# SwiGLU scratch tiles in the expert phase: separate tags for the main path, the shared 2 KiB tag for the overflow paths

A Trainium2 kernel in Tile, reviewed for correctness before it was run.

## The reference

~~~python
import math
import jax, jax.numpy as jnp
from jax import lax
import numpy as np
D_MODEL = 1024
BATCH = 1
SEQ = 256
DEPTH = 1
CHUNK = 64
A_HEADS = 8
A_LATENT = 128
IDX_HEADS = 8
IDX_DIM = 64
TOPK_KEYS_MAX = 256
A_QBLOCK = 64
REL_BUCKETS = 32
REL_MAX_DIST = 128
SSM_D_INNER = 1024
SSM_HEADDIM = 64
SSM_HEADS = SSM_D_INNER // SSM_HEADDIM
SSM_GROUPS = 4
SSM_STATE = 128
SSM_CONV = 4
SSM_CONV_DIM = SSM_D_INNER + 2 * SSM_GROUPS * SSM_STATE
DT_MIN = 0.001
DT_MAX = 0.1
N_EXPERTS = 32
TOPK_EXPERTS = 4
D_FF_EXPERT = D_MODEL
SWIGLU_LIMIT = 7.0
SWIGLU_ALPHA = 1.702
MOE_BLOCK = 256
DEEPNORM_ALPHA = (2.0 * DEPTH) ** 0.25
DEEPNORM_BETA = (8.0 * DEPTH) ** -0.25
LN_EPS = 1e-5
IN_SPLITS = (A_HEADS * A_LATENT, A_LATENT, IDX_HEADS * IDX_DIM, IDX_DIM, IDX_HEADS,
             SSM_D_INNER, SSM_CONV_DIM, SSM_HEADS, D_MODEL, D_MODEL)
D_IN_PROJ = sum(IN_SPLITS)
kernel_name = "hybrid_dsa_ssd_moe_streaming_block"
def layer_norm(x, eps=LN_EPS):
    x32 = x.astype(jnp.float32)
    mu = jnp.mean(x32, -1, keepdims=True)
    var = jnp.mean(jnp.square(x32 - mu), -1, keepdims=True)
    return ((x32 - mu) * lax.rsqrt(var + eps)).astype(x.dtype)
def rms_norm(x, w, eps=LN_EPS):
    x32 = x.astype(jnp.float32)
    y = x32 * lax.rsqrt(jnp.mean(jnp.square(x32), -1, keepdims=True) + eps)
    return y.astype(x.dtype) * w
def t5_bucket(rel):
    half = REL_BUCKETS // 2
    max_exact = half // 2
    ret = (rel > 0).astype(jnp.int32) * half
    n = jnp.abs(rel)
    nf = jnp.maximum(n, 1).astype(jnp.float32)
    large = max_exact + (jnp.log(nf / max_exact) / math.log(REL_MAX_DIST / max_exact)
                         * (half - max_exact)).astype(jnp.int32)
    large = jnp.minimum(large, half - 1)
    return ret + jnp.where(n < max_exact, n, large)
def sparse_indexed_attention(q, kv, iq, ik, iw, rel_bias):
    bsz, seq = kv.shape[0], kv.shape[1]
    n_sel = min(TOPK_KEYS_MAX, seq // 4)
    n_blk = seq // A_QBLOCK
    key_chunk = jnp.arange(seq, dtype=jnp.int32) // CHUNK
    q_pos = jnp.arange(seq, dtype=jnp.int32).reshape(n_blk, A_QBLOCK)
    def blocks(a):
        return jnp.swapaxes(a.reshape(bsz, n_blk, A_QBLOCK, *a.shape[2:]), 0, 1)
    gather_keys = jax.vmap(lambda a, i: a[i])
    def one_block(args):
        qb, iqb, iwb, pos = args
        q_chunk = pos // CHUNK
        idx = jnp.einsum('bqhd,bsd->bqhs', iqb, ik) * IDX_DIM ** -0.5
        score = jnp.einsum('bqhs,bqh->bqs', jax.nn.relu(idx), iwb).astype(jnp.float32)
        admissible = key_chunk[None, :] <= q_chunk[:, None]
        score = jnp.where(admissible[None], score, -jnp.inf)
        _, sel = lax.top_k(score, n_sel)
        kv_sel = gather_keys(kv, sel)
        logits = jnp.einsum('bqhc,bqkc->bqhk', qb, kv_sel).astype(jnp.float32) * A_LATENT ** -0.5
        bias = rel_bias[t5_bucket(sel - pos[None, :, None])].astype(jnp.float32)
        logits = logits + jnp.transpose(bias, (0, 1, 3, 2))
        valid = (sel // CHUNK) <= q_chunk[None, :, None]
        logits = jnp.where(valid[:, :, None, :], logits, -jnp.inf)
        probs = jax.nn.softmax(logits, axis=-1).astype(kv.dtype)
        return jnp.einsum('bqhk,bqkc->bqhc', probs, kv_sel)
    out = lax.map(one_block, (blocks(q), blocks(iq), blocks(iw), q_pos))
    return jnp.swapaxes(out, 0, 1).reshape(bsz, seq, A_HEADS * A_LATENT)
def segsum(a):
    t = a.shape[-1]
    cs = jnp.cumsum(a, axis=-1)
    d = cs[..., :, None] - cs[..., None, :]
    return jnp.where(jnp.tril(jnp.ones((t, t), dtype=bool)), d, -jnp.inf)
def ssd_mixer(z, xbc, dt_raw, conv_w, conv_b, dt_bias, a_log, d_skip, norm_w):
    bsz, seq = xbc.shape[0], xbc.shape[1]
    n_ch = seq // CHUNK
    hpg = SSM_HEADS // SSM_GROUPS
    xbc = lax.conv_general_dilated(xbc, conv_w[:, None, :], window_strides=(1,),
                                   padding=((SSM_CONV - 1, 0),),
                                   dimension_numbers=('NWC', 'WIO', 'NWC'),
                                   feature_group_count=SSM_CONV_DIM) + conv_b
    xbc = jax.nn.silu(xbc)
    xs, bm, cm = jnp.split(xbc, [SSM_D_INNER, SSM_D_INNER + SSM_GROUPS * SSM_STATE], axis=-1)
    xs = xs.reshape(bsz, n_ch, CHUNK, SSM_GROUPS, hpg, SSM_HEADDIM)
    bm = bm.reshape(bsz, n_ch, CHUNK, SSM_GROUPS, SSM_STATE)
    cm = cm.reshape(bsz, n_ch, CHUNK, SSM_GROUPS, SSM_STATE)
    dt = jax.nn.softplus((dt_raw + dt_bias).astype(jnp.float32))
    a = -jnp.exp(a_log.astype(jnp.float32))
    dt = dt.reshape(bsz, n_ch, CHUNK, SSM_GROUPS, hpg)
    a_dt = jnp.transpose(dt * a.reshape(SSM_GROUPS, hpg), (0, 3, 4, 1, 2))
    xdt = xs * dt[..., None]
    a_cs = jnp.cumsum(a_dt, axis=-1)
    lmat = jnp.exp(segsum(a_dt))
    cb = jnp.einsum('bclgn,bcsgn->bcgls', cm, bm)
    y_diag = jnp.einsum('bcgls,bgrcls,bcsgrp->bclgrp', cb, lmat, xdt)
    decay_states = jnp.exp(a_cs[..., -1:] - a_cs)
    states = jnp.einsum('bclgn,bgrcl,bclgrp->bcgrpn', bm, decay_states, xdt)
    chunk_decay = jnp.exp(a_cs[..., -1])
    def step(h, inp):
        st, dec = inp
        return h * dec[..., None, None] + st, h
    h0 = jnp.zeros((bsz, SSM_GROUPS, hpg, SSM_HEADDIM, SSM_STATE), states.dtype)
    _, prev = lax.scan(step, h0, (jnp.swapaxes(states, 0, 1), jnp.moveaxis(chunk_decay, -1, 0)))
    prev = jnp.swapaxes(prev, 0, 1)
    y_off = jnp.einsum('bclgn,bcgrpn,bgrcl->bclgrp', cm, prev, jnp.exp(a_cs))
    y = y_diag + y_off + xs * d_skip.reshape(SSM_GROUPS, hpg)[:, :, None]
    y = y.reshape(bsz, seq, SSM_D_INNER) * jax.nn.silu(z)
    yg = y.reshape(bsz, seq, SSM_GROUPS, SSM_D_INNER // SSM_GROUPS).astype(jnp.float32)
    yg = yg * lax.rsqrt(jnp.mean(jnp.square(yg), -1, keepdims=True) + LN_EPS)
    return yg.reshape(bsz, seq, SSM_D_INNER).astype(z.dtype) * norm_w
def moe_ffn(u, w_router, b_router, w1, b1, w2, b2):
    bsz, seq, d = u.shape
    n_tok = bsz * seq
    n_asg = n_tok * TOPK_EXPERTS
    xt = u.reshape(n_tok, d)
    logits = (xt @ w_router + b_router).astype(jnp.float32)
    top_val, top_idx = lax.top_k(logits, TOPK_EXPERTS)
    gates = jax.nn.softmax(top_val, axis=-1).astype(u.dtype)
    e_flat = top_idx.reshape(n_asg)
    tok_flat = jnp.arange(n_asg, dtype=jnp.int32) // TOPK_EXPERTS
    g_flat = gates.reshape(n_asg)
    order = jnp.argsort(e_flat)
    e_sorted = e_flat[order]
    counts = jax.ops.segment_sum(jnp.ones((n_asg,), jnp.int32), e_flat, num_segments=N_EXPERTS)
    starts = jnp.cumsum(counts) - counts
    padded = (counts + MOE_BLOCK - 1) // MOE_BLOCK * MOE_BLOCK
    pends = jnp.cumsum(padded)
    pstarts = pends - padded
    dest = pstarts[e_sorted] + jnp.arange(n_asg, dtype=jnp.int32) - starts[e_sorted]
    n_blocks = n_asg // MOE_BLOCK + N_EXPERTS
    n_slots = n_blocks * MOE_BLOCK
    slot_tok = jnp.zeros((n_slots,), jnp.int32).at[dest].set(tok_flat[order])
    slot_gate = jnp.zeros((n_slots,), u.dtype).at[dest].set(g_flat[order])
    block_start = jnp.arange(n_blocks, dtype=jnp.int32) * MOE_BLOCK
    block_expert = jnp.minimum(jnp.sum(block_start[:, None] >= pends[None, :], axis=1), N_EXPERTS - 1)
    def expert_block(acc, inp):
        tok, g, e = inp
        h = xt[tok] @ w1[e] + b1[e]
        gate, up = h[:, :D_FF_EXPERT], h[:, D_FF_EXPERT:]
        gate = jnp.minimum(gate, SWIGLU_LIMIT)
        up = jnp.clip(up, -SWIGLU_LIMIT, SWIGLU_LIMIT)
        act = (up + 1.0) * gate * jax.nn.sigmoid(SWIGLU_ALPHA * gate)
        y = act @ w2[e] + b2[e]
        return acc.at[tok].add(y * g[:, None]), None
    acc, _ = lax.scan(expert_block, jnp.zeros((n_tok, d), xt.dtype),
                      (slot_tok.reshape(n_blocks, MOE_BLOCK), slot_gate.reshape(n_blocks, MOE_BLOCK),
                       block_expert))
    return acc.reshape(bsz, seq, d)
def setup_inputs(seed: int = 0) -> dict:
    key = jax.random.key(seed)
    ks = jax.random.split(key, 28)
    def nrm(k, shape, scale):
        return jax.random.normal(k, shape, jnp.float32) * scale
    u_dt = jax.random.uniform(ks[11], (DEPTH, SSM_HEADS), jnp.float32)
    dt0 = jnp.exp(u_dt * (math.log(DT_MAX) - math.log(DT_MIN)) + math.log(DT_MIN))
    return {
        'x': nrm(ks[0], (BATCH, SEQ, D_MODEL), 1.0),
        'c': nrm(ks[1], (BATCH, D_MODEL), 1.0),
        'w_mod': nrm(ks[2], (DEPTH, D_MODEL, 6 * D_MODEL), 0.5 * D_MODEL ** -0.5),
        'b_mod': nrm(ks[3], (DEPTH, 6 * D_MODEL), 0.02),
        'w_in': nrm(ks[4], (DEPTH, D_MODEL, D_IN_PROJ), D_MODEL ** -0.5),
        'kv_norm_w': 1.0 + nrm(ks[5], (DEPTH, A_LATENT), 0.1),
        'idx_k_norm_w': 1.0 + nrm(ks[6], (DEPTH, IDX_DIM), 0.1),
        'idx_k_norm_b': nrm(ks[7], (DEPTH, IDX_DIM), 0.02),
        'rel_bias': nrm(ks[8], (REL_BUCKETS, A_HEADS), 0.5),
        'conv_w': nrm(ks[9], (DEPTH, SSM_CONV, SSM_CONV_DIM), SSM_CONV ** -0.5),
        'conv_b': nrm(ks[10], (DEPTH, SSM_CONV_DIM), 0.02),
        'dt_bias': dt0 + jnp.log(-jnp.expm1(-dt0)),
        'a_log': jnp.log(jax.random.uniform(ks[12], (DEPTH, SSM_HEADS), jnp.float32, 1.0, 16.0)),
        'd_skip': 1.0 + nrm(ks[13], (DEPTH, SSM_HEADS), 0.1),
        'ssm_norm_w': 1.0 + nrm(ks[14], (DEPTH, SSM_D_INNER), 0.1),
        'w_proj_a': nrm(ks[15], (DEPTH, A_HEADS * A_LATENT, D_MODEL), (A_HEADS * A_LATENT) ** -0.5),
        'w_proj_b': nrm(ks[16], (DEPTH, SSM_D_INNER, D_MODEL), SSM_D_INNER ** -0.5),
        'w_out': nrm(ks[17], (DEPTH, D_MODEL, D_MODEL), DEEPNORM_BETA * D_MODEL ** -0.5),
        'ln1_g': 1.0 + nrm(ks[18], (DEPTH, D_MODEL), 0.1),
        'ln1_b': nrm(ks[19], (DEPTH, D_MODEL), 0.02),
        'w_router': nrm(ks[20], (DEPTH, D_MODEL, N_EXPERTS), D_MODEL ** -0.5),
        'b_router': nrm(ks[21], (DEPTH, N_EXPERTS), 0.01),
        'w1': nrm(ks[22], (DEPTH, N_EXPERTS, D_MODEL, 2 * D_FF_EXPERT), D_MODEL ** -0.5),
        'b1': nrm(ks[23], (DEPTH, N_EXPERTS, 2 * D_FF_EXPERT), 0.02),
        'w2': nrm(ks[24], (DEPTH, N_EXPERTS, D_FF_EXPERT, D_MODEL), DEEPNORM_BETA * D_FF_EXPERT ** -0.5),
        'b2': nrm(ks[25], (DEPTH, N_EXPERTS, D_MODEL), 0.02),
        'ln2_g': 1.0 + nrm(ks[26], (DEPTH, D_MODEL), 0.1),
        'ln2_b': nrm(ks[27], (DEPTH, D_MODEL), 0.02),
    }
def reference(x, c, w_mod, b_mod, w_in, kv_norm_w, idx_k_norm_w, idx_k_norm_b, rel_bias,
              conv_w, conv_b, dt_bias, a_log, d_skip, ssm_norm_w, w_proj_a, w_proj_b, w_out,
              ln1_g, ln1_b, w_router, b_router, w1, b1, w2, b2, ln2_g, ln2_b):
    bsz, seq, _ = x.shape
    split_at = np.cumsum(IN_SPLITS)[:-1].tolist()
    for l in range(DEPTH):
        mod = jax.nn.silu(c) @ w_mod[l] + b_mod[l]
        shift1, scale1, gate1, shift2, scale2, gate2 = [m[:, None, :] for m in jnp.split(mod, 6, axis=-1)]
        u = layer_norm(x) * (1.0 + scale1) + shift1
        proj = u @ w_in[l]
        q_a, kv_a, iq, ik, iw, z, xbc, dt_raw, g_a, g_b = jnp.split(proj, split_at, axis=-1)
        q_a = q_a.reshape(bsz, seq, A_HEADS, A_LATENT)
        kv_a = rms_norm(kv_a, kv_norm_w[l])
        iq = iq.reshape(bsz, seq, IDX_HEADS, IDX_DIM)
        ik = layer_norm(ik) * idx_k_norm_w[l] + idx_k_norm_b[l]
        iw = iw * IDX_HEADS ** -0.5
        o_a = sparse_indexed_attention(q_a, kv_a, iq, ik, iw, rel_bias)
        o_b = ssd_mixer(z, xbc, dt_raw, conv_w[l], conv_b[l], dt_bias[l], a_log[l],
                        d_skip[l], ssm_norm_w[l])
        merged = jax.nn.sigmoid(g_a) * (o_a @ w_proj_a[l]) + jax.nn.sigmoid(g_b) * (o_b @ w_proj_b[l])
        x = layer_norm(DEEPNORM_ALPHA * x + gate1 * (merged @ w_out[l])) * ln1_g[l] + ln1_b[l]
        u2 = layer_norm(x) * (1.0 + scale2) + shift2
        y = moe_ffn(u2, w_router[l], b_router[l], w1[l], b1[l], w2[l], b2[l])
        x = layer_norm(DEEPNORM_ALPHA * x + gate2 * y) * ln2_g[l] + ln2_b[l]
    return x
_drawn_inputs = setup_inputs
def setup_inputs(seed=0):
    import zlib
    import numpy as np
    out = dict(_drawn_inputs(seed))
    spreads = {}
    factors = {'b_mod': 4.306,
     'kv_norm_w': 8.0,
     'idx_k_norm_w': 8.0,
     'idx_k_norm_b': 8.0,
     'rel_bias': 7.255,
     'conv_b': 8.0,
     'd_skip': 8.0,
     'ssm_norm_w': 6.309,
     'ln1_b': 2.698,
     'b_router': 38.697,
     'b1': 26.738,
     'b2': 8.0,
     'ln2_b': 3.132}
    for name, (base, spread) in spreads.items():
        noise = np.random.default_rng([zlib.crc32(name.encode()), seed]).standard_normal(out[name].shape)
        drawn = base * np.exp(spread * noise) if base else spread * noise
        out[name] = __import__('jax').numpy.asarray(drawn.astype(out[name].dtype))
    for name, factor in factors.items():
        out[name] = (out[name] * factor).astype(out[name].dtype)
    return out
~~~

## The kernel before

This version deadlocked:

~~~text
DeadlockException: Deadlock detected!
Tile gu_3883 (needed by I-3864, BassTileConditionalBlock from kernel.py::1314) is waiting for a slot of tag 't2k' of pool 'moe' (bufs=4); only 2 of that tag's slots are held (by gu_3815, gu_3822), but this control-flow block can't start until as many are free as its body uses.
If the tiles on a line above must be live at the same time, raise bufs= for their tag or give some of them another tag.
  line 1516, in kernel: arrays = build(nc, inputs)
  line 1509, in build: with tile.TileContext(nc) as tc:
~~~

Parts that the change does not touch are left out, as marked.

~~~python
import math
from contextlib import ExitStack
import numpy as np
import concourse.bass as bass
import concourse.tile as tile
from concourse import mybir
from concourse._compat import with_exitstack
F32 = mybir.dt.float32
F32R = mybir.dt.float32r
BF = mybir.dt.bfloat16
I32 = mybir.dt.int32
AF = mybir.ActivationFunctionType
OP = mybir.AluOpType
AX = mybir.AxisListType
PSUM = bass.MemoryType.PSUM
P = 128
D = 1024
S = 256
KD = 8
NH = 8
NE = 32
EPS = 1e-5
SWIGLU_LIMIT = 7.0
SWIGLU_ALPHA = 1.702
ALPHA = 2.0 ** 0.25
BIG = 1e30
GONE = -3e38
C_Q, C_KV, C_IQ, C_IK, C_Z, C_XBC, C_DT, C_GA, C_GB = 0, 1024, 1152, 1664, 1736, 2760, 4808, 4824, 5848
UNIT = 2048
RING_A = 4
RING_B = 9
RING_C = 4
EARLY = 4
# ... lines 34 to 39 left out
DQ = 2
UG = (1, 3, 5)
SPL = 0
HW = {1: 2, 2: 2, 3: 2, 4: 6}
WARM = [0, 4, 16, 8, 1]
NA = 512
NB = 768
MARK = 0
MSB = (1, 3, 5, 6, 7)
MSZ = (0, 1, 2)
MSF = (1, 2, 3, 4, 5)
MSG = (0, 1, 2)
W512 = 5
M = 64
OVER = 128
FULL = M + OVER
LATE = 2
def shape_constants():
# ... lines 58 to 63 left out
    iota = np.tile(np.concatenate([p % 32 + 1, p % 64 + 1, p + 1]).astype(f32)[None, :], (P, 1))
# ... lines 65 to 81 left out
def kernel_body(ctx, tc, A, out, dbg=None):
# ... lines 83 to 86 left out
    V = nc.vector
    G = nc.gpsimd
    def dump(name, ap):
        if dbg is not None and (dbg is True or name in dbg):
            t = nc.dram_tensor("dbg_" + name, ap.shape, ap.dtype, kind="ExternalOutput").ap()
# ... lines 92 to 94 left out
    const = ctx.enter_context(tc.tile_pool(name="const", bufs=1))
    ring_a = ctx.enter_context(tc.tile_pool(name="ring_a", bufs=1))
    ring_b = ctx.enter_context(tc.tile_pool(name="ring_b", bufs=1))
    dram = ctx.enter_context(tc.tile_pool(name="dram", bufs=1, space=bass.MemoryType.DRAM))
    mstack = ExitStack()
    mgp = mstack.enter_context(tc.tile_pool(name="mgp", bufs=1, side="right"))
    fstack = ExitStack()
    fp = fstack.enter_context(tc.tile_pool(name="front", bufs=1))
    ps = fstack.enter_context(tc.tile_pool(name="fps", bufs=1, space=PSUM))
    def ring_tile():
        return ring_a.tile([P, UNIT], F32, name="wa", bufs=RING_A)
# ... lines 106 to 117 left out
    cst = const.tile([P, 672], F32, name="cst")
# ... lines 119 to 125 left out
    x_t = const.tile([P, 2, D], F32, name="x_t")
    n2 = const.tile([P, 2, D], F32, name="n2")
    modT = const.tile([P, 48], F32, name="modT")
    b1s = const.tile([96, 2048], BF, name="b1s")
    mod_d = dram.tile([3, 4, 512], F32, name="mod_d")
    epst = const.tile([P, 1], F32, name="epst")
    V.memset(epst, EPS)
    identb = const.tile([P, P], BF, name="identb")
    V.tensor_copy(identb, ident)
    zb = const.tile([P, P], BF, name="zb")
    G.memset(zb, 0.0)
    onesb = const.tile([P, P], BF, name="onesb")
# ... lines 138 to 140 left out
    def ln_stats(pool, src, n):
        nch = (n + 511) // 512
        st = pool.tile([P, nch, 6], F32, name="ln_st", bufs=2)
        for i in range(nch):
            V.bn_stats(out=st[:, i, :], in_=src[:, i * 512:min(n, (i + 1) * 512)])
        mv = pool.tile([P, 4], F32, name="ln_mv", bufs=4)
# ... lines 147 to 150 left out
    def b8f(nm, dt=F32):
        return ring_b.tile([P, UNIT], dt, name=nm, tag="wb", bufs=RING_B)
    def b8(nm, dt=F32):
        return b8f(nm, dt).rearrange("p (k s) -> p k s", k=KD)
    def w512(nm):
        return fp.tile([P, 512], F32, name=nm, tag="w512", bufs=W512)
    def w256(nm):
        return fp.tile([P, S], F32, name=nm, tag="w256", bufs=4)
    def pj():
        return ps.tile([P, 512], F32, name="pj", bufs=3)
    def pm():
        return ps.tile([P, 512], F32, name="pm", bufs=3)
    def ptr():
        return ps.tile([P, 512], F32, name="ptr", bufs=2)
    ones = fp.tile([P, P], F32, name="ones")
# ... lines 166 to 168 left out
    prmT = fp.tile([P, 104], F32, name="prmT")
    cT = fp.tile([P, KD], F32, name="cT")
# ... lines 171 to 174 left out
    def mod_bias(part):
        bm = fp.tile([P, 512], F32, name="bm")
# ... lines 177 to 184 left out
    def mod_step_v(part, k):
        w = mod_load(part, k)[:, 0, :]
        if k == 0:
            macc[part] = mgp.tile([P, UNIT], F32, name="macc%d" % part, tag="mgT%d" % part)
# ... lines 189 to 247 left out
    def after(ins, blk):
        tc.add_manual_dep(ins.ins, blk, mybir.DependencyInfo(mybir.DependencyClass.NoSync, mybir.DependencyReason.DATA),
# ... lines 250 to 261 left out
    def w_parts():
        return [mgp.tile([P, KD * P], F32R, name=nm, bufs=3) for nm in ("wh", "wl")]
# ... lines 264 to 268 left out
    def half_prod(t, h, parts, ns=(0, 1, 2)):
        wh, wl = parts
        for n, (w, u) in enumerate(((wh, uTh), (wh, uTl), (wl, uTh))):
            if n not in ns:
                continue
            for i in range(4):
                k = 4 * h + i
                for a in range(2):
                    mm(t[:, a * S:(a + 1) * S], lhsT=w[:, i, a * P:(a + 1) * P], rhs=u[:, k, :],
                       start=False, stop=(k == KD - 1 and n == 2), skip_group_check=True)
    xt = [pj(), pj(), pj(), pm()]
    for t in xt:
        mm(t, lhsT=zb, rhs=identb[:, None, :].to_broadcast([P, 4, P]), start=True, stop=False, skip_group_check=True)
    mwa = []
    for q in range(4):
# ... lines 284 to 325 left out
    dtb = fp.tile([P, 2], F32, name="dtb")
    relb = fp.tile([32, NH], F32, name="relb")
    t5 = b8f("t5")[0:32, 0:384]
    cst2 = fp.tile([P, 512], F32, name="cst2")
    cst3 = b8f("cst3")[:, 0:384]
    kvw = fp.tile([P, P], F32, name="kvw")
    ikw = fp.tile([P, 2, 64], F32, name="ikw")
    dskip = fp.tile([P, 8], F32, name="dskip")
# ... lines 334 to 396 left out
    macch = mgp.tile([P, UNIT], F32, name="macch", tag="mgT1")[:, 0:1024]
    for q in range(4):
# ... lines 399 to 412 left out
        if q == DQ:
            for i in range(2):
                mm(mph[32 * i:32 * i + 32, :], lhsT=ones[:, 0:32], rhs=macch[:, i * 512:(i + 1) * 512],
                   start=True, stop=False, skip_group_check=True)
        if q >= DQ:
            mod_half_step(mph, q, mwb[q], DQ)
# ... lines 419 to 455 left out
    def rel_bias():
        rps = pm()
        relw = fp.tile([32, P], F32, name="relw")
# ... lines 459 to 462 left out
        r_d = dram.tile([P, 8, 385], F32, name="r_d")
# ... lines 464 to 488 left out
    acol = fp.tile([P, 2], F32, name="acol")[96:112, :]
# ... lines 490 to 509 left out
    dtT = fp.tile([P, 2, 64], F32, name="dtT")
# ... lines 511 to 515 left out
    ncs = fp.tile([P, 2, 16], F32, name="ncs")
    suf = fp.tile([P, 16], F32, name="suf")
    c3 = fp.tile([96, 384], BF, name="c3")
    G.memset(c3, 0.0)
    sel3 = fp.tile([96, 16], BF, name="sel3")
# ... lines 521 to 523 left out
    mask3b = fp.tile([P, 384], BF, name="mask3b")
# ... lines 525 to 557 left out
    kvn = fp.tile([P, 2, P], F32, name="kvn")
    kvT = fp.tile([P, S], F32, name="kvT")
    ikT = fp.tile([P, S], F32, name="ikT")
    wq = fp.tile([P, 2, NH], F32, name="wq")
# ... lines 562 to 576 left out
    def b1_split():
# ... lines 578 to 584 left out
        b1_d = dram.tile([3, P, 512], BF, name="b1_d")
# ... lines 586 to 588 left out
    def kv_chain(tt):
# ... lines 590 to 592 left out
        st = fp.tile([P, 4], F32, name="kst", bufs=2)
# ... lines 594 to 605 left out
        ikx = fp.tile([P, 3, 64], F32, name="ikx")
# ... lines 607 to 625 left out
    def ssd_a(b):
        g = b // 2
        if b % 2 == 0:
            cb = fp.tile([P, 384], F32, name="cb", bufs=2)
# ... lines 630 to 634 left out
        for hh in range(2):
            h = 2 * b + hh
            r = pm()
            mm(r[:, 0:384], lhsT=identb, rhs=mask3b, start=True, stop=False, skip_group_check=True)
            mm(r[:, 0:384], lhsT=sel3[:, h:h + 1].to_broadcast([96, P]), rhs=c3, start=False, stop=True,
               skip_group_check=True)
            lm = fp.tile([P, 384], F32, name="lm", bufs=3)
# ... lines 642 to 645 left out
    def ssd_b(b):
        yps = ptr()
        for hh in range(2):
            h = 2 * b + hh
            lm = lms[h]
            o = yps[64 * hh:64 * hh + 64, 0:S]
            mm(o, lhsT=xdt[:, 0, h * 64:(h + 1) * 64], rhs=lm[:, 0:S], start=True, stop=False, skip_group_check=True)
            mm(o[:, P:S], lhsT=xdt[:, 1, h * 64:(h + 1) * 64], rhs=lm[:, S:S + P], start=False, stop=True,
               skip_group_check=True)
        V.scalar_tensor_tensor(yT[:, b, :], xs[:, b, :], dskip[:, b:b + 1], yps[:, 0:S], op0=OP.mult, op1=OP.add)
# ... lines 656 to 693 left out
    def idx_mm(tt):
        nk = (tt + 1) * P
        off = S - nk
        sco = fp.tile([P, S], F32, name="sco", bufs=2)[:, 0:nk]
# ... lines 698 to 712 left out
    def topk(tt):
        sco = scos[tt]
        m8 = fp.tile([P, 8], F32, name="m8", bufs=2)
# ... lines 716 to 766 left out
    def p_gate(cg, pr, mid=None):
        t = pair(slab(cg + pr * 256), mid)
        sg = w512("sg")
        act(sg, t, AF.Sigmoid)
        sgs[cg, pr] = sg
    mob = b8("mob")
    mgTh = mgp.tile([P, UNIT], F32R, name="mgTh", tag="mgT1").rearrange("p (k s) -> p k s", k=KD)
    mgTl = mgp.tile([P, UNIT], F32R, name="mgTl", tag="mgT2").rearrange("p (k s) -> p k s", k=KD)
    def p_merge(cg, pr):
# ... lines 776 to 780 left out
        for a in range(2):
            prod(t[:, a * S:(a + 1) * S], w[:, :, a * P:(a + 1) * P], xh, xl)
        sg = sgs[cg, pr]
        mo = flat(mob[:, 2 * pr:2 * pr + 2, :])
        if cg == C_GB:
            V.tensor_tensor(mo, sg, t, op=OP.mult)
        else:
            V.tensor_tensor(sg, sg, t, op=OP.mult)
            V.tensor_tensor(mo, mo, sg, op=OP.add)
            split(mo, flat(mgTh[:, 2 * pr:2 * pr + 2, :]), flat(mgTl[:, 2 * pr:2 * pr + 2, :]))
    PTs, lgs = {}, {}
    def att_a(tt, hg):
# ... lines 793 to 804 left out
        sm = fp.tile([P, 3, 4], F32, name="sm", bufs=2)
# ... lines 806 to 823 left out
    def att_c(tt):
        for hg in range(2):
            t = pm()
            for st in range(tt + 1):
                mm(t, lhsT=kvn[:, st, :], rhs=PTs[tt][:, st, hg * 4:(hg + 1) * 4, :], start=(st == 0), stop=(st == tt))
            hs, ts = slice(hg * 4, (hg + 1) * 4), slice(tt * P, (tt + 1) * P)
            split(t.rearrange("p (a b) -> p a b", a=4), oaTh[:, hs, ts], oaTl[:, hs, ts])
    ahg = [(1, 0), (1, 1), (1, 2), (1, 3), (0, 0), (0, 1)]
    att_a(*ahg[0])
# ... lines 833 to 867 left out
    NR = RING_A + RING_B + RING_C
    ring_i = [0]
    def ring2():
# ... lines 871 to 874 left out
        if EARLY + RING_A <= i < EARLY + RING_A + RING_C:
            return ring_c.tile([P, UNIT], F32, name="wc", bufs=RING_C)
# ... lines 877 to 912 left out
    wrm = lnp.tile([P, KD, NE], F32, name="wrm")
    nc.scalar.dma_start(wrt, A["w_router"][0].rearrange("(k p) e -> p k e", p=P))
    ws = rwt[:, 256:384].rearrange("p (j e) -> p j e", j=4)
    wsb = lnp.tile([P, 4, NE], F32, name="wsb")
    wv4 = rwt[:, 384:416].rearrange("p (j k) -> p j k", j=4)
    sc2 = const.tile([P, KD], F32, name="sc2")
# ... lines 919 to 970 left out
    ring_c = ctx.enter_context(tc.tile_pool(name="ring_c", bufs=1, reuse_waits="tile"))
    rstack = ExitStack()
    ps = rstack.enter_context(tc.tile_pool(name="ops", bufs=1, space=PSUM, reuse_waits="tile"))
    l36 = const.tile([P, 2, 36], F32, name="l36")
    mskb = const.tile([P, 2, NE], BF, name="mskb")
    rm8 = const.tile([P, 2, 8], F32, name="rm8")
    for j in range(4):
        G.memset(l36[:, :, 32 + j:33 + j], -(2.0 ** (100 + j)))
    po = [[ps.tile([P, 512], F32, name="po%d%d" % (tt, hf)) for hf in range(2)] for tt in range(2)]
    st1 = lnp.tile([P, 2, 4, 6], F32, name="st1")
    pw = ps.tile([P, 512], F32, name="pw")
    pr = ps.tile([P, 512], F32, name="pr")
# ... lines 983 to 997 left out
    lgt = lnp.tile([P, 2, 2, NE], F32, name="lgt")
    mv1, mv2 = ([lnp.tile([P, 6], F32, name="ln_mv", bufs=4) for _ in range(2)] for _ in range(2))
    stb = [lnp.tile([P, 2, 6], F32, name="st2", bufs=2) for _ in range(2)]
# ... lines 1001 to 1015 left out
    def route_turn(tt, k0, n):
        t = ps.tile([P, 512], F32, name="pt", bufs=2)
# ... lines 1018 to 1039 left out
    def norm_g(tt, c0):
        r = x_t[:, tt, c0:]
        sa(r, r, AF.Identity, bias=mv1[tt][:, 4:5], scale=mv1[tt][:, 3:4])
        seq("G", G.tensor_tensor(r, r, l1g[:, c0:], op=OP.mult))
        seq("G", G.tensor_tensor(r, r, l1b[:, c0:], op=OP.add))
    def bn2(tt, i):
        sv(V.bn_stats, out=stb[tt][:, i, :], in_=x_t[:, tt, i * 512:(i + 1) * 512])
    def logit_a(tt):
        sv(V.scalar_tensor_tensor, lgt[:, tt, 0, :], wsb[:, 3, :], mv1[tt][:, 4:5], wsb[:, 2, :], op0=OP.mult, op1=OP.add)
    def logit_b(tt):
        sv(V.scalar_tensor_tensor, lgt[:, tt, 0, :], prt[tt][:, 0:NE], mv1[tt][:, 3:4], lgt[:, tt, 0, :],
           op0=OP.mult, op1=OP.add)
    def logit_c(tt):
        mv = mv2[tt]
        sv(V.tensor_scalar, mv[:, 5:6], mv[:, 0:1], -1.0, None, op0=OP.mult)
        sv(V.scalar_tensor_tensor, lgt[:, tt, 1, :], wsb[:, 1, :], mv[:, 5:6], lgt[:, tt, 0, :], op0=OP.mult, op1=OP.add)
    def second_apply(tt):
        mv = mv2[tt]
        for c in range(2):
            cs = slice(c * 512, (c + 1) * 512)
            sa(n2[:, tt, cs], x_t[:, tt, cs], AF.Identity, bias=mv[:, 4:5], scale=mv[:, 3:4])
    def top4():
        l, m8 = [l36[:, tt, 0:NE] for tt in range(2)], [rm8[:, tt, :] for tt in range(2)]
        rk = [lnp.tile([P, 36], F32, name="rk", bufs=2) for _ in range(2)]
        for tt in range(2):
            sv(V.scalar_tensor_tensor, l[tt], lgt[:, tt, 1, :], mv2[tt][:, 3:4], wsb[:, 0, :], op0=OP.mult, op1=OP.add)
        for tt in range(2):
            sv(V.max, out=m8[tt], in_=l[tt])
        for tt in range(2):
            sv(V.tensor_copy, m8[tt][:, 4:8], l36[:, tt, 32:36])
        for tt in range(2):
            sv(V.match_replace, out=rk[tt], in_to_replace=m8[tt], in_values=l36[:, tt, :], imm_value=GONE)
        for tt in range(2):
            sv(V.tensor_scalar, mskb[:, tt, :], rk[tt][:, 0:NE], -2e38, None, op0=OP.is_lt)
    for hf in range(2):
        wos = []
        for kk in range(2):
            w = load_rows(A["w_out"][0][kk * 512:(kk + 1) * 512, hf * 512:(hf + 1) * 512])
            for a in range(2):
                q = 2 * kk + a
                if hf and q == 3:
                    v = b8f("wo", F32R)
                    wh, wl = v[:, 0:D], v[:, D:2 * D]
                else:
                    wh, wl = w_parts()
                wh, wl = (v.rearrange("p (k c) -> p k c", k=2) for v in (wh, wl))
                split(w[:, a * 2:a * 2 + 2, :], wh, wl, G if hf and a else V)
                wos.append((wh, wl))
                if hf == 0:
                    for i in range(2):
                        for tt in range(2):
                            out_mm(tt, hf, 2 * q + i, wh[:, i, :], wl[:, i, :])
        if hf == 0:
            for tt in range(2):
                out_add(tt, 0, G)
    def add_a(tt, c0, c1):
        sv(V.tensor_tensor, lo[:, D + c0:D + c1], po[tt][1][:, c0 - 512:c1 - 512], g1b[:, c0:c1], op=OP.mult)
        sv(V.tensor_tensor, x_t[:, tt, c0:c1], x_t[:, tt, c0:c1], lo[:, D + c0:D + c1], op=OP.add)
    def bn1(tt, c0, c1):
        for c in range(c0 // 256, c1 // 256):
            sv(V.bn_stats, out=st1[:, tt, c, :], in_=x_t[:, tt, c * 256:(c + 1) * 256])
    def last_mm(tt, cs):
        for k in range(KD):
            wh, wl = wos[k // 2]
            j = out_mm(tt, 1, k, wh[:, k % 2, :], wl[:, k % 2, :], cs)
        order["T"] = j.ins.name
    last_mm(0, slice(0, 512))
    t0 = route_turn(0, 0, 4)
    add_a(0, 512, 1024)
    bn1(0, 512, 1024)
    route_copy(0, 0, 4, t0)
    aggr(mv1[0], st1[:, 0])
    last_mm(1, slice(0, 256))
    t0 = route_turn(0, 4, 4)
    route_copy(0, 4, 4, t0)
    norm_a(0, 0, NA)
    stats_rs(mv1[0])
    norm_g(0, NA)
    add_a(1, 512, 768)
    norm_b(0, 0, NA)
    bn1(1, 512, 768)
    bn2(0, 0)
    last_mm(1, slice(256, 512))
    add_a(1, 768, 1024)
    bn1(1, 768, 1024)
    t1 = route_turn(1, 0, 4)
    route_copy(1, 0, 4, t1)
    route_mm(0, range(WARM[1]))
    dummies(WARM[0])
    t1 = route_turn(1, 4, 4)
    route_mm(0, range(WARM[1], 8))
    aggr(mv1[1], st1[:, 1])
    route_copy(1, 4, 4, t1)
    bn2(0, 1)
    norm_a(1, 0, NB)
    aggr(mv2[0], stb[0])
    stats_rs(mv1[1])
    norm_g(1, NB)
    logit_a(0)
    norm_b(1, 0, NB)
    logit_b(0)
    stats_rs(mv2[0])
    bn2(1, 0)
    second_apply(0)
    route_mm(1, range(8))
    dummies(WARM[2])
    logit_a(1)
    logit_c(0)
    logit_b(1)
    bn2(1, 1)
    aggr(mv2[1], stb[1])
    logit_c(1)
    stats_rs(mv2[1])
    second_apply(1)
    top4()
    dump("x1", x_t)
    dump("n2", n2)
    rstack.close()
    mstack.close()
    mp = ctx.enter_context(tc.tile_pool(name="moe", bufs=1, side="right", reuse_waits="tile"))
    ps = ctx.enter_context(tc.tile_pool(name="mps", bufs=1, space=PSUM, reuse_waits="tile"))
    load_more(NR - EARLY)
    acc = [[ps.tile([P, 512], F32, name="acc%d%d" % (tt, hf)) for hf in range(2)] for tt in range(2)]
    X = [ps.tile([P, 512], F32, name="px%d" % i) for i in range(2)]
    Y = [ps.tile([P, 512], F32, name="py%d" % i) for i in range(2)]
    gates = mp.tile([P, 2, NE], F32, name="gates")
    posm = mp.tile([P, 2, NE], F32, name="posm")
    gp = mp.tile([P, 2, NE, 3], BF, name="gp")
    cnt = mp.tile([P, NE + 1], I32, name="cnt")
    trsb = mp.tile([P, P], BF, name="trsb")
    G.tensor_copy(trsb, trs)
    selc = mp.tile([96, NE], BF, name="selc")
    for j in range(3):
        G.tensor_copy(selc[32 * j:32 * j + 32, :], ident[0:32, 0:32])
    t = X[0]
    spe(mm, t[:, 0:32], lhsT=trsb, rhs=mskb[:, 0, :], start=True, stop=True, skip_group_check=True)
    spe(mm, t[:, 32:64], lhsT=trsb, rhs=mskb[:, 1, :], start=True, stop=False, skip_group_check=True)
    spe(mm, t[:, 32:64], lhsT=onesb, rhs=mskb[:, 0, :], start=False, stop=True, skip_group_check=True)
    spe(mm, t[:, 64:96], lhsT=onesb, rhs=mskb[:, 0, :], start=True, stop=False, skip_group_check=True)
    spe(mm, t[:, 64:96], lhsT=onesb, rhs=mskb[:, 1, :], start=False, stop=True, skip_group_check=True)
    for tt in range(2):
        for nh in range(2):
            spe(mm, acc[tt][nh], lhsT=zb, rhs=identb[:, None, :].to_broadcast([P, 4, P]), start=True, stop=False,
                skip_group_check=True)
    pw = Y[1]
    dummies(WARM[4])
    sv(V.scalar_tensor_tensor, flat(posm), t[:, 0:64], 1.0, flat(mskb), op0=OP.add, op1=OP.mult)
    most = mp.tile([P, 1], F32, name="most")
    sv(V.tensor_reduce, out=most, in_=t[:, 64:96], axis=AX.X, op=OP.max)
    sv(V.tensor_copy, cnt[:, 0:NE], t[:, 64:96])
    sv(V.tensor_copy, cnt[:, NE:NE + 1], most)
    dump("posm", posm)
    dump("cnt", cnt)
    def buf(nm, shape, dt=F32, bufs=1, tag=None):
        return mp.tile([P] + shape, dt, name=nm, tag=tag or nm, bufs=bufs)
    def wide(nm, dt=F32):
        return buf(nm, [512], dt, 4, "t2k")
    aT = buf("aT", [512])
    xo = buf("xo", [KD, OVER])
    aTo = buf("aTo", [KD, OVER])
    b1v = b1s.rearrange("p (g c) -> p g c", g=2)
    io = {M: iota64, OVER: iota128}
    def onehot(oh, e, io, base):
        for tt in range(2):
            if base:
                V.tensor_scalar(oh[:, tt, :], io, float(base), posm[:, tt, e:e + 1], op0=OP.add, op1=OP.is_equal)
            else:
                V.tensor_scalar(oh[:, tt, :], io, posm[:, tt, e:e + 1], None, op0=OP.is_equal)
    def hots(e, m, base):
        gth = buf("hg%d" % m, [2, m], bufs=2 if m == M else 1)
        put = buf("hp%d" % m, [2, P], BF, 2 if m == M else 1)
        onehot(gth, e, io[m][:, 0:m], base)
        onehot(put, e, io[m], base)
        return gth, put
    def gather(oh, m, x, banks):
        n = 512 // m
        for g in range(KD // n):
            t = banks[g]
            for i in range(n):
                for tt in range(2):
                    mm(t[:, i * m:(i + 1) * m], lhsT=n2[:, tt, cut(n * g + i)], rhs=oh[:, tt, :], start=(tt == 0),
                       stop=(tt == 1), skip_group_check=True)
            ks = slice(n * g, n * g + n)
            o = x[:, ks, 0:m]
            V.tensor_tensor(o, t.rearrange("p (a s) -> p a s", a=n), sc2[:, ks].unsqueeze(2).to_broadcast([P, n, m]),
                            op=OP.mult)
            G.tensor_tensor(o, o, sh2[:, ks].unsqueeze(2).to_broadcast([P, n, m]), op=OP.add)
    def slots(e, oh, t, nm, bufs):
        sT, gs = buf("sT" + nm, [2, P], F32R, bufs), buf("gs" + nm, [1], F32, bufs)
        tb = t.bitcast(BF)
        for tt in range(2):
            tr(tb[:, tt * P:(tt + 1) * P], oh[:, tt, :], identb)
        for tt in range(2):
            mm(t[:, 256:259], lhsT=oh[:, tt, :], rhs=gp[:, tt, e, :], start=(tt == 0), stop=(tt == 1),
               skip_group_check=True)
        V.tensor_copy(flat(sT), tb[:, 0:256])
        V.tensor_reduce(out=gs, in_=t[:, 256:259], axis=AX.X, op=OP.add)
        return sT, gs
    def swiglu(h):
        gu, w = wide("gu"), 256
        gt, ut = gu[:, 0:w], gu[:, w:2 * w]
        V.tensor_scalar(gt, h[:, 0:w], SWIGLU_LIMIT, None, op0=OP.min)
        sg = wide("sgm")[:, 0:w]
        act(sg, gt, AF.Sigmoid, scale=SWIGLU_ALPHA)
        V.tensor_scalar(ut, h[:, w:2 * w], -SWIGLU_LIMIT, SWIGLU_LIMIT, op0=OP.max, op1=OP.min)
        V.scalar_tensor_tensor(ut, ut, 1.0, gt, op0=OP.add, op1=OP.mult)
        V.tensor_tensor(ut, ut, sg, op=OP.mult)
        return ut
    def first_bias(e, h):
        for ph in range(2):
            for j in range(2):
                c = ph * 512 + j * 256
                mm(h[ph][M * j:M * j + M, :], lhsT=selc[:, e:e + 1].to_broadcast([96, M]), rhs=b1v[:, :, c:c + 256],
                   start=True, stop=False, skip_group_check=True)
    def first_mm(w, x, h, k):
        for ph in range(2):
            for j in range(2):
                c = ph * 512 + j * 256
                mm(h[ph][M * j:M * j + M, :], lhsT=x[:, k, 0:M], rhs=w[:, :, c:c + 256], start=False,
                   stop=(k == KD - 1), skip_group_check=True)
    def turn(u, h, ph):
        for c in range(2):
            tr(h[:, cut(c)], u[:, cut(c)], ident)
        act(aT[:, ph * 256:ph * 256 + 256], h[:, 0:256], AF.Copy)
    def second_mm(w, y, k):
        j = k % 2
        b = k // 4 * 256 + k % 2 * P + k % 4 // 2 * M
        mm(y[M * j:M * j + M, :], lhsT=aT[:, b:b + M], rhs=w, start=(k < 2), stop=(k >= KD - 2), skip_group_check=True)
    def w2_part(e, k, nh):
        if e < NE - 1:
            return wt[e * 12 + KD + k // 2][:, k % 2, nh * 512:(nh + 1) * 512]
        return wt[e * 12 + KD + nh * 2 + k // 4][:, k % 4, :]
    def scale_y(y, gs, tag=None):
        v = [wide(nm, F32R) if tag else buf(nm, [512], F32R, 2) for nm in ("yh", "yl")]
        act(v[0], y, AF.Copy, scale=gs)
        V.scalar_tensor_tensor(v[1], y, gs, v[0].bitcast(F32), op0=OP.mult, op1=OP.subtract)
        return v
    def scatter(nh, sT, v):
        for tt in range(2):
            for y in v:
                mm(acc[tt][nh], lhsT=sT[:, tt, :], rhs=y, start=False, stop=False, skip_group_check=True)
    counts = {}
    def load_count(e):
        counts[e] = nc.values_load(cnt[0:1, e:e + 1], min_val=0, max_val=256)
    over = {}
    def over_in(e):
        gth, put = hots(e, OVER, M)
        gather(gth, OVER, xo, (X[1], Y[1]))
        over[e] = slots(e, put, X[1], "o", 1)
    def over_first(e, ph):
        hs = X[1], Y[1]
        for i, h in enumerate(hs):
            c = ph * 512 + i * 256
            mm(h, lhsT=selc[:, e:e + 1].to_broadcast([96, P]), rhs=b1v[:, :, c:c + 256], start=True, stop=False,
               skip_group_check=True)
        for k in range(KD):
            for i, h in enumerate(hs):
                c = ph * 512 + i * 256
                mm(h, lhsT=xo[:, k, :], rhs=wt[e * 12 + k][:, :, c:c + 256], start=False, stop=(k == KD - 1),
                   skip_group_check=True)
        us = [swiglu(h) for h in hs]
        t = X[1]
        for i, u in enumerate(us):
            for c in range(2):
                tr(t[:, cut(2 * i + c)], u[:, cut(c)], ident)
        act(aTo[:, 4 * ph:4 * ph + 4, :], t.rearrange("p (a s) -> p a s", a=4), AF.Copy)
    def over_second(e, nhs):
        for nh in nhs:
            y = (X[0], Y[0])[nh]
            for k in range(KD):
                mm(y, lhsT=aTo[:, k, :], rhs=w2_part(e, k, nh), start=(k == 0), stop=(k == KD - 1),
                   skip_group_check=True)
            scatter(nh, over[e][0], scale_y(y, over[e][1], "t2k"))
    def if_over(e, f):
        with tc.If(counts[e] > M):
            f()
    def rest(e, dw):
        gth, put = hots(e, M, FULL)
        x = xo[:, :, 0:M]
        gather(gth, M, x, (X[1],))
        sg = slots(e, put, Y[1], "o", 1)
        h = X[0], Y[0]
        first_bias(e, h)
        for k in range(KD):
            nc.sync.dma_start(dw, w1[e, cut(k), :])
            first_mm(dw.rearrange("p (g c) -> p g c", g=2), x, h, k)
        for ph in range(2):
            turn(swiglu(h[ph]), h[ph], ph)
        y = X[1], Y[1]
        for q in range(4):
            v = dw.rearrange("p (a n) -> p a n", n=D)
            nc.sync.dma_start(v, w2[e, q * 256:(q + 1) * 256, :].rearrange("(a p) n -> p a n", p=P))
            for k in range(2 * q, 2 * q + 2):
                for nh in range(2):
                    second_mm(v[:, k % 2, nh * 512:(nh + 1) * 512], y[nh], k)
        for nh in range(2):
            scatter(nh, sg[0], scale_y(y[nh], sg[1], "t2k"))
    def gate_values():
        for tt in range(2):
            m8 = rm8[:, tt, :]
            nm = buf("rnm", [4], bufs=2)
            V.tensor_scalar(nm[:, 0:1], m8[:, 0:1], -1.0, None, op0=OP.mult)
            ex = buf("rex", [NE], bufs=2)
            act(ex, l36[:, tt, 0:NE], AF.Exp, bias=nm[:, 0:1])
            V.tensor_tensor(ex, ex, mskb[:, tt, :], op=OP.mult)
            V.tensor_reduce(out=nm[:, 1:2], in_=ex, axis=AX.X, op=OP.add)
            V.reciprocal(out=nm[:, 2:3], in_=nm[:, 1:2])
            V.tensor_scalar(gates[:, tt, :], ex, nm[:, 2:3], None, op0=OP.mult)
        dump("gates", gates)
        gr = buf("gr", [2, NE])
        V.tensor_copy(gp[:, :, :, 0], gates)
        V.tensor_tensor(gr, gates, gp[:, :, :, 0], op=OP.subtract)
        V.tensor_copy(gp[:, :, :, 1], gr)
        V.tensor_tensor(gr, gr, gp[:, :, :, 1], op=OP.subtract)
        V.tensor_copy(gp[:, :, :, 2], gr)
    st2 = buf("st2", [2, 2, 6])
    def res(tt, hf, eng):
        cs = slice(hf * 512, (hf + 1) * 512)
        tmp = wide("ftmp")
        V.tensor_tensor(tmp, acc[tt][hf], fin[0][:, cs], op=OP.mult)
        eng.tensor_tensor(x_t[:, tt, cs], x_t[:, tt, cs], tmp, op=OP.add)
    def res_stats(tt, hf):
        V.bn_stats(out=st2[:, tt, hf, :], in_=x_t[:, tt, hf * 512:(hf + 1) * 512])
    fin = {}
    def fin_split():
        r, o = wt["fin"], ring2()
        fin[0], fin[1] = o[:, 0:D], o[:, D:2 * D]
        o = ring2()
        fin[2] = o[:, 0:D]
        h = o[:, D:2 * D].bitcast(BF)[0:96, 0:D]
        V.memset(h, 0.0)
        for j in range(3):
            V.tensor_copy(h[32 * j:32 * j + 3, :], r)
            if j < 2:
                V.tensor_tensor(r, r, h[32 * j:32 * j + 3, :], op=OP.subtract)
        fin[3] = h
    def fin_row(i, hf, t):
        cs = slice(hf * 512, (hf + 1) * 512)
        mm(t, lhsT=selc[:, i:i + 1].to_broadcast([96, P]), rhs=fin[3][:, cs], start=True, stop=True,
           skip_group_check=True)
        if hf:
            V.tensor_copy(fin[i][:, cs], t)
        else:
            act(fin[i][:, cs], t, AF.Copy)
    FC = 768, 864
    fmv = [buf("fmv", [6], bufs=2) for _ in range(2)]
    def fin_mv(tt):
        mv = fmv[tt]
        V.bn_aggr(out=mv[:, 0:2], in_=st2[:, tt])
        act(mv[:, 2:3], mv[:, 1:2], AF.Sqrt, bias=epst)
    def fin_a(tt):
        a = x_t[:, tt, 0:FC[tt]]
        V.scalar_tensor_tensor(a, a, fmv[tt][:, 0:1], fin[1][:, 0:FC[tt]], op0=OP.subtract, op1=OP.mult)
    def fin_nb(tt):
        mv = fmv[tt]
        V.reciprocal(out=mv[:, 3:4], in_=mv[:, 2:3])
        V.scalar_tensor_tensor(mv[:, 4:5], mv[:, 0:1], -1.0, mv[:, 3:4], op0=OP.mult, op1=OP.mult)
    def fin_b(tt):
        mv, fc = fmv[tt], FC[tt]
        a, b = x_t[:, tt, 0:fc], x_t[:, tt, fc:]
        act(b, b, AF.Identity, bias=mv[:, 4:5], scale=mv[:, 3:4])
        G.tensor_tensor(b, b, fin[1][:, fc:], op=OP.mult)
        G.tensor_tensor(b, b, fin[2][:, fc:], op=OP.add)
        V.scalar_tensor_tensor(a, a, mv[:, 3:4], fin[2][:, 0:fc], op0=OP.mult, op1=OP.add)
        o = out[0, tt * P:(tt + 1) * P, :]
        (nc.scalar if tt else nc.sync).dma_start(o[:, 0:fc], a)
        nc.sync.dma_start(o[:, fc:], b)
    order_all = ctx.enter_context(tc.manual_schedule())
    xs_, puts, sgs = {}, {}, {}
    def ready(e, bank):
        gth, puts[e] = hots(e, M, 0)
        xs_[e] = buf("xg", [KD, M], bufs=2)
        return lambda: gather(gth, M, xs_[e], (bank,))
    ready(0, X[1])()
    late = []
    for e in range(NE):
        last = e == NE - 1
        load_count(e)
        ahead = None if last else ready(e + 1, X[1])
        h, y = (X[0], Y[0]), (X[1], Y[1])
        first_bias(e, h)
        for k in range(KD):
            first_mm(wt[e * 12 + k], xs_[e], h, k)
            if k == 1:
                for v in late:
                    scatter(*v)
                if e == 0:
                    gate_values()
            if k == 3:
                if ahead:
                    ahead()
                else:
                    for i in range(3):
                        for hf in range(2):
                            fin_row(i, hf, (X[1], Y[1])[hf])
            if k == 5:
                sgs[e] = slots(e, puts[e], Y[1], "", 2)
        us = [swiglu(t) for t in h]
        if_over(e, lambda: over_in(e))
        if_over(e, lambda: over_first(e, 0))
        if_over(e, lambda: over_first(e, 1))
        load_more(KD)
        for ph in range(2):
            turn(us[ph], h[ph], ph)
        sT, gs = sgs[e]
        if not last:
            for k in range(KD):
                for nh in range(2):
                    second_mm(w2_part(e, k, nh), y[nh], k)
            if_over(e, lambda: over_second(e, (0, 1)))
            load_more(3 if e == LATE else 4)
            late = [(nh, sT, scale_y(y[nh], gs)) for nh in range(2)]
        if e == 0:
            V.tensor_scalar(flat(x_t), flat(x_t), ALPHA, None, op0=OP.mult)
        if e == LATE:
            dw = ring2()
            worst = nc.values_load(cnt[0:1, NE:NE + 1], min_val=0, max_val=256)
            with tc.If(worst > FULL):
                for i in range(NE):
                    n = nc.values_load(cnt[0:1, i:i + 1], min_val=0, max_val=256)
                    with tc.If(n > FULL):
                        rest(i, dw)
        if e == NE - 3:
            gTs = wide("gTs")[0:32, :]
            b2s = wt["b2"]
            for tt in range(2):
                t = (X[0], Y[0])[tt]
                tr(t[0:32, 0:P], gates[:, tt, :], ident)
                V.tensor_copy(gTs[:, tt * P:(tt + 1) * P], t[0:32, 0:P])
            for tt in range(2):
                for nh in range(2):
                    mm(acc[tt][nh], lhsT=gTs[:, tt * P:(tt + 1) * P], rhs=b2s[:, nh * 512:(nh + 1) * 512], start=False,
                       stop=False, skip_group_check=True)
            load_more(1)
        if e == NE - 2:
            fin_split()
    e = NE - 1
    for nh in range(2):
        for k in range(KD):
            second_mm(w2_part(e, k, nh), y[nh], k)
        if_over(e, lambda: over_second(e, (nh,)))
        scatter(nh, sT, scale_y(y[nh], gs))
        if nh == 0:
            for tt in range(2):
                res(tt, 0, G)
# ... lines 1485 to 1497 left out
_INS = ['x', 'c', 'w_mod', 'b_mod', 'w_in', 'kv_norm_w', 'idx_k_norm_w', 'idx_k_norm_b', 'rel_bias', 'conv_w', 'conv_b',
        'dt_bias', 'a_log', 'd_skip', 'ssm_norm_w', 'w_proj_a', 'w_proj_b', 'w_out', 'ln1_g', 'ln1_b', 'w_router',
        'b_router', 'w1', 'b1', 'w2', 'b2', 'ln2_g', 'ln2_b']
def build(nc, inputs, dbg=None):
# ... lines 1502 to 1504 left out
    for name, a in items:
        arrays["in_" + name] = a
        aps[name] = nc.dram_tensor("in_" + name, a.shape, mybir.dt.from_np(a.dtype), kind="ExternalInput").ap()
    out = nc.dram_tensor("out", (1, S, D), F32, kind="ExternalOutput").ap()
# ... lines 1509 to 1511 left out
def kernel(**inputs):
    import concourse.bacc as bacc
    from concourse.bass_utils import run_bass_kernel_spmd
    nc = bacc.Bacc("TRN2", target_bir_lowering=False, num_devices=1)
    arrays = build(nc, inputs)
    r = run_bass_kernel_spmd(nc, [arrays], core_ids=[0])
    return r.results[0]["out"]
~~~

## The change

The change gives the always-executed SwiGLU its own SBUF tiles, two `gu` tiles of 512 floats and two `sgm` tiles of 256 floats. The two `gu` results that stay live across the conditional overflow blocks therefore no longer occupy slots of the shared tag `t2k`. The overflow code in `over_first` and `rest` passes `spare=True` and draws `go` and `so` from `t2k`, whose four slots are then free when a block starts.

~~~diff
--- before.py
+++ after.py
@@ -1193,8 +1193,10 @@
     def buf(nm, shape, dt=F32, bufs=1, tag=None):
         return mp.tile([P] + shape, dt, name=nm, tag=tag or nm, bufs=bufs)
     def wide(nm, dt=F32):
         return buf(nm, [512], dt, 4, "t2k")
+    def act_tiles(spare):
+        return (wide("go"), wide("so")) if spare else (buf("gu", [512], bufs=2), buf("sgm", [256], bufs=2))
     aT = buf("aT", [512])
     xo = buf("xo", [KD, OVER])
     aTo = buf("aTo", [KD, OVER])
     b1v = b1s.rearrange("p (g c) -> p g c", g=2)
@@ -1234,13 +1236,13 @@
                skip_group_check=True)
         V.tensor_copy(flat(sT), tb[:, 0:256])
         V.tensor_reduce(out=gs, in_=t[:, 256:259], axis=AX.X, op=OP.add)
         return sT, gs
-    def swiglu(h):
-        gu, w = wide("gu"), 256
+    def swiglu(h, spare=False):
+        (gu, sg), w = act_tiles(spare), 256
         gt, ut = gu[:, 0:w], gu[:, w:2 * w]
         V.tensor_scalar(gt, h[:, 0:w], SWIGLU_LIMIT, None, op0=OP.min)
-        sg = wide("sgm")[:, 0:w]
+        sg = sg[:, 0:w]
         act(sg, gt, AF.Sigmoid, scale=SWIGLU_ALPHA)
         V.tensor_scalar(ut, h[:, w:2 * w], -SWIGLU_LIMIT, SWIGLU_LIMIT, op0=OP.max, op1=OP.min)
         V.scalar_tensor_tensor(ut, ut, 1.0, gt, op0=OP.add, op1=OP.mult)
         V.tensor_tensor(ut, ut, sg, op=OP.mult)
@@ -1296,9 +1298,9 @@
             for i, h in enumerate(hs):
                 c = ph * 512 + i * 256
                 mm(h, lhsT=xo[:, k, :], rhs=wt[e * 12 + k][:, :, c:c + 256], start=False, stop=(k == KD - 1),
                    skip_group_check=True)
-        us = [swiglu(h) for h in hs]
+        us = [swiglu(h, True) for h in hs]
         t = X[1]
         for i, u in enumerate(us):
             for c in range(2):
                 tr(t[:, cut(2 * i + c)], u[:, cut(c)], ident)
@@ -1323,9 +1325,9 @@
         for k in range(KD):
             nc.sync.dma_start(dw, w1[e, cut(k), :])
             first_mm(dw.rearrange("p (g c) -> p g c", g=2), x, h, k)
         for ph in range(2):
-            turn(swiglu(h[ph]), h[ph], ph)
+            turn(swiglu(h[ph], True), h[ph], ph)
         y = X[1], Y[1]
         for q in range(4):
             v = dw.rearrange("p (a n) -> p a n", n=D)
             nc.sync.dma_start(v, w2[e, q * 256:(q + 1) * 256, :].rearrange("(a p) n -> p a n", p=P))
~~~

## The check

The check is the build for the chip, then a run in the instruction-level simulator with its race detector on. The run must end, and the outputs must be finite and agree with the reference within bounds. The ways it can end:

A. it passes
B. a data race: two accesses to the same memory (SBUF, PSUM or DRAM) that nothing orders, a PSUM bank conflict among them
C. a semaphore race: a wait that different increments can meet, or an increment or clear that is not ordered with a wait and can change what the wait sees
D. deadlock or hang: instructions wait on each other for ever, whether the build finds the cycle, the simulator stops, or the run times out
E. NaN or inf turns up in an output or on the way
F. wrong values: finite, but they differ from the reference by more than the check allows
G. a read of memory that was never written or still holds another tile's data, or an access out of bounds
H. the build refuses the kernel: no space, an operand or instruction that the hardware rules do not allow, or a check of the builder such as low-precision accumulation
I. the chip stops the program with an error

## The review, before the run

**The reported deadlock.** In the old code the main trip left two `gu` tiles in `t2k` until `turn(us[ph], h[ph], ph)`. That call comes after the three `if_over` blocks. `over_first` needs two activation tiles and two sigmoid tiles from the same four slots, and only two were free. Now `act_tiles(False)` uses tags `gu` and `sgm`, so the main trip holds none of `t2k` there.

**Slots of `t2k`, user by user (bufs=4).**
- `over_first` takes `go`, `so`, `go`, `so`, four at most. The last reader is the transpose of each `u` in the same block, so all are free at its end.
- `over_second(e, (0, 1))` takes `yh`, `yl` twice, four in all. `scatter` in that block reads them.
- In the last trip `over_second(e, (nh,))` takes two. The `ftmp` tiles of `res` lie between the two calls, and their readers are issued before the second block.
- `gTs` at `NE - 3` is read by the four `acc` matmuls directly after it, before the next trip's block.

No `t2k` tile lives from outside a block across that block's start.

**Slots of the new tags.** Each trip writes two `gu` and two `sgm`. `sgm` dies at `V.tensor_tensor(ut, ut, sg, op=OP.mult)`. `gu` dies at `turn`, before the next trip's `swiglu`. Two buffers of each are enough, and no conditional body uses these tags.

**`rest`, the place that deserves the least trust.** It draws four `go`/`so` and four `yh`/`yl` from `t2k` per expert, inside 32 nested blocks. These die in sequence: `turn` frees each `go` before the `scale_y` tiles are needed, so peak use fits four.

It also takes an `hp64` tile through `hots(e, M, FULL)`. One of the two `hp64` slots is held there, because `puts[3]` is read only in trip 3. One free slot is enough if the scheduler counts peak need. If it demanded every slot of a tag that the body recycles, this block would stall next. The old build stopped at trip 0, so its message says nothing about this block. The `hg64` slots are both free, because `ahead()` has already gathered at `k == 3`. `sTo` and `gso` are released by `over_second`.

**Space per partition.** The rings hold 17 × 8192 = 139264 bytes. The visible `const` tiles add about 24.7 KB. The `moe` pool was about 39.6 KB:
- `t2k` 8192
- `yh`/`yl` 8192
- `xo` and `aTo` 8192
- `xg` 4096
- `aT` 2048
- `sT` and `sTo` 3072
- one-hots about 3.6 KB
- small tiles about 2.3 KB

The change adds 4096 + 2048 bytes, which gives about 45.8 KB. The sum is about 209.7 KB against about 212,800 bytes, roughly the 208 KiB that the Trainium skill's SBUF page leaves after the descriptor scratch. About 3 KB remains. Omitted allocations could consume it, but the pools for the earlier phase are all closed once `mstack.close()` has run.

**Shapes and uninitialised reads.** `gu` is 512 wide, and `gt` and `ut` are its halves. `sg[:, 0:w]` is the whole `sgm` tile, or half of `so`. Only the written half of `so` is read. The unpacking `(gu, sg), w = act_tiles(spare), 256` is correct.

**PSUM.** It is unchanged. `over_in` and `over_first` use `X[1]`/`Y[1]` after `slots` has evacuated `Y[1]` and before the main `second_mm`. `over_second` uses `X[0]`/`Y[0]` after `turn` has copied out. The `acc` banks are opened once with the zero matmul, and later matmuls use `start=False`.

**Ordering.** The new tiles are ordinary pool tiles, so their dependencies are tracked. No semaphore is hand-written in this code.

**Numerics.** The SwiGLU operations, their order and dtypes are unchanged. Slot ranges 0–63, 64–191 and 192–255 still cover every count up to 256.

Chances: A 0.68, B 0.03, C 0.01, D 0.14, E 0.01, F 0.04, G 0.02, H 0.06, I 0.01.

Forecast: A

## The result

The version deadlocked.

~~~text
DeadlockException: Deadlock detected!
Tile hp64_4664 (needed by I-4647, BassTileConditionalBlock from kernel.py::1459) is waiting for a slot of tag 'hp64' (without tag= or offset=, a tile's tag is its name) of pool 'moe' (bufs=2); only 1 of that tag's slots is held (by hp64_4346), but this control-flow block can't start until as many are free as its body uses.
If the tiles on a line above must be live at the same time, raise bufs= for their tag or give some of them another tag.
  line 1518, in kernel: arrays = build(nc, inputs)
  line 1511, in build: with tile.TileContext(nc) as tc:
~~~

## The repair

A later version passed the same check. Against the failing version:

~~~diff
--- before.py
+++ after.py
@@ -1202,20 +1202,20 @@
     b1v = b1s.rearrange("p (g c) -> p g c", g=2)
     io = {M: iota64, OVER: iota128}
     def onehot(oh, e, io, base):
         for tt in range(2):
             if base:
                 V.tensor_scalar(oh[:, tt, :], io, float(base), posm[:, tt, e:e + 1], op0=OP.add, op1=OP.is_equal)
             else:
                 V.tensor_scalar(oh[:, tt, :], io, posm[:, tt, e:e + 1], None, op0=OP.is_equal)
     def hots(e, m, base):
-        gth = buf("hg%d" % m, [2, m], bufs=2 if m == M else 1)
-        put = buf("hp%d" % m, [2, P], BF, 2 if m == M else 1)
+        gth = buf("hgo" if base else "hg", [2, OVER if base else M], bufs=1 if base else 2)[:, :, 0:m]
+        put = buf("hpo" if base else "hp", [2, P], BF, 1 if base else 2)
         onehot(gth, e, io[m][:, 0:m], base)
         onehot(put, e, io[m], base)
         return gth, put
     def gather(oh, m, x, banks):
         n = 512 // m
         for g in range(KD // n):
             t = banks[g]
             for i in range(n):
                 for tt in range(2):
~~~

## Why

**Which block waits.** The message puts the waiter at `kernel.py::1459`. In the version before, the `TileContext` line is 1509 and it is now 1511, so the text has moved down two lines. Counting back from the left-out range that starts at 1485 gives line 1457 in the old text, `with tc.If(worst > FULL):`. The waiter is therefore the outer block of trip `e == LATE`, that is trip 2. Its body holds 32 calls `rest(i, dw)`.

**Holder and waiter in code order.**
1. In trip 2, `ahead = None if last else ready(e + 1, X[1])` calls `hots(3, M, 0)`. That writes `puts[3]`, a tile of tag `hp64`.
2. At `k == 5` of trip 2, `slots(e, puts[e], Y[1], "", 2)` makes the last read of `puts[2]`. From here exactly one `hp64` tile is live, `puts[3]`. The message says one slot is held, by `hp64_4346`.
3. At the end of trip 2 comes the block. Each `rest` calls `hots(e, M, FULL)`. With `m == M`, its one-hot is also tagged `hp64`, with bufs=2.
4. In trip 3, at `k == 5`, `slots` reads `puts[3]` for the last time.

The block waits for the slot of `puts[3]`, which was written before it. That slot is freed only by a reader that comes after it. The reader cannot move ahead of the block: it writes `Y[1]`, and the block writes and reads `Y[1]` earlier in the code. The cycle is closed.

**The arithmetic.** One slot of two was free and the block still could not start. The count its body needs is therefore more than one. In code order a `rest` has only one such tile live at a time, from `hots` to `slots`. The requirement is thus not the peak of live tiles. The body writes 32 tiles through a two-slot tag and is charged both slots.

**Part played by the change.** The change did not create this fault. The lines of `hots` and `rest` that cause it are the same in both versions. Moving the main SwiGLU off `t2k` removed the earlier stop, and the build then reached this one. Both stops have the same form: a tag shared between a tile that lives across a block and the block's own tiles.

**The repair.** The curing line is `put = buf("hpo" if base else "hp", [2, P], BF, 1 if base else 2)`. The callers in blocks pass base 64 (`M`) or 192 (`FULL`), so they draw `hpo`. The main loop passes 0 and draws `hp`. The block now needs no `hp` slot. Its single `hpo` slot is free, because the tile that `over_in` takes is read by `slots` inside `over_in`'s own block. This is a cure, since the cross dependency is gone.

The `hg`/`hgo` line was not needed for this message. Both `hg64` slots were free at that point, because the gather for expert 3 runs at `k == 3` of trip 2. The slice `[:, :, 0:m]` only lets both widths share `hgo`. The total bytes per partition stay the same. Only the whole repair was run. Retagging `put` alone is not run.

**Not settled.** The exact rule by which a body's need is counted is not shown. If it is the number of tiles capped at bufs, raising bufs to 3 would raise the need to 3 and fail again with one held. That is not run.

## On a chip

The build raises the exception while it schedules, so no program exists to run on a chip. In code order each `rest` needs only one live `hp64` tile, so one free slot would suffice expert by expert; it is the builder's reservation for the whole block that cannot be met. This rests on the tool message and the code.

## The review in hindsight

The review named the cause and chose another letter. Under `rest` it found that "One of the two `hp64` slots is held there, because `puts[3]` is read only in trip 3", and added "If it demanded every slot of a tag that the body recycles, this block would stall next."

The step that went wrong is "One free slot is enough if the scheduler counts peak need." Peak need was assumed and not checked. The same assumption stands behind "so peak use fits four".

The review then set the evidence aside with "its message says nothing about this block". Yet the printed message words the condition in terms of the body of a control-flow block: the block "can't start until as many are free as its body uses". That wording speaks of use, not of the largest number live at once. With 32 calls of `rest` each writing an `hp64` tile, that reading gives both slots against one free.

The `t2k` stop could not tell the two readings apart. `over_first` has three tiles live at its peak and four in total, and only two slots were free. The open question called for more than 0.14 on D.

The slot counts for `t2k`, `gu`, `sgm` and `hg64` were right.

## What to carry to other kernels

When a tile lives across a conditional block, check every tag that the block's body also draws from, and count the slots free at the block's start against all the slots of the tag that the body may use, not just against its peak of live tiles. A body that writes many tiles through one tag can claim every slot of it, so a single slot held from outside until after the block can be enough to deadlock. Each of the two failing builds here reported one such tag. After fixing one, run the same count over the other tags of every block.
